# A change to a kernel

A Trainium2 kernel in Tile for eight cores. Each change is traced through the code before it is run; then its result is given, and at the end why.

## The inputs

From the reference program:

~~~python
D_MODEL = 1024
BATCH = 1
SEQ = 256
DEPTH = 2
CHUNK = 64
N_META = 16
Q_BLOCK = 128
EPS = 1e-6
ROPE_THETA = 10000.0
RET_HEADS = 4
RET_QK_DIM = 128
RET_V_DIM = 128
RET_QK_W = RET_HEADS * RET_QK_DIM
RET_WIDTH = RET_HEADS * RET_V_DIM
MLA_HEADS = 4
MLA_NOPE = 128
MLA_ROPE = 64
MLA_V = 128
MLA_Q_RANK = 256
MLA_KV_RANK = 128
MLA_WIDTH = MLA_HEADS * MLA_V
MIX_WIDTH = RET_WIDTH + MLA_WIDTH
IN_SIZES = (RET_QK_W, RET_QK_W, RET_WIDTH, RET_WIDTH, MLA_Q_RANK, MLA_KV_RANK, MLA_ROPE)
D_IN = sum(IN_SIZES)
IN_SPLITS = tuple(int(s) for s in np.cumsum(IN_SIZES)[:-1])
D_FF = 3584
N_EXPERTS = 8
TOP_K = 2
N_DENSE = (DEPTH + 1) // 2
N_MOE = DEPTH // 2
kernel_name = "hybrid_retention_mla_moe_chunk_causal"
_drawn_inputs = setup_float32
def setup_float32(seed: int = 0) -> dict:
    key = jax.random.key(0)
    ks = jax.random.split(key, 24)
    f32 = jnp.float32
    def nrm(k, shape, fan_in):
        return jax.random.normal(k, shape, f32) * (fan_in ** -0.5)
    def gain(k, shape):
        return 1.0 + 0.02 * jax.random.normal(k, shape, f32)
    return {
        "x": jax.random.normal(ks[0], (BATCH, SEQ, D_MODEL), f32),
        "meta_tokens": jax.random.normal(ks[1], (N_META, D_MODEL), f32),
        "attn_norm": gain(ks[2], (DEPTH, D_MODEL)),
        "w_in": nrm(ks[3], (DEPTH, D_MODEL, D_IN), D_MODEL),
        "q_norm": gain(ks[4], (DEPTH, MLA_Q_RANK)),
        "w_uq": nrm(ks[5], (DEPTH, MLA_Q_RANK, MLA_HEADS * (MLA_NOPE + MLA_ROPE)), MLA_Q_RANK),
        "kv_norm": gain(ks[6], (DEPTH, MLA_KV_RANK)),
        "w_ukv": nrm(ks[7], (DEPTH, MLA_KV_RANK, MLA_HEADS * (MLA_NOPE + MLA_V)), MLA_KV_RANK),
        "ret_out_gain": gain(ks[8], (DEPTH, RET_WIDTH)),
        "mla_out_gain": gain(ks[9], (DEPTH, MLA_WIDTH)),
        "w_out": nrm(ks[10], (DEPTH, MIX_WIDTH, D_MODEL), MIX_WIDTH),
        "ffn_norm": gain(ks[11], (DEPTH, D_MODEL)),
        "dense_w_gate": nrm(ks[12], (N_DENSE, D_MODEL, D_FF), D_MODEL),
        "dense_w_up": nrm(ks[13], (N_DENSE, D_MODEL, D_FF), D_MODEL),
        "dense_w_down": nrm(ks[14], (N_DENSE, D_FF, D_MODEL), D_FF),
        "router_w": nrm(ks[15], (N_MOE, D_MODEL, N_EXPERTS), D_MODEL),
        "moe_w_gate": nrm(ks[16], (N_MOE, N_EXPERTS, D_MODEL, D_FF), D_MODEL),
        "moe_w_up": nrm(ks[17], (N_MOE, N_EXPERTS, D_MODEL, D_FF), D_MODEL),
        "moe_w_down": nrm(ks[18], (N_MOE, N_EXPERTS, D_FF, D_MODEL), D_FF),
        "final_norm": gain(ks[19], (D_MODEL,)),
    }
def setup_float32(seed=0):
    import zlib
    import numpy as np
    out = dict(_drawn_inputs(seed))
    spreads = {}
    factors = {'ret_out_gain': 4.641, 'final_norm': 8.163, 'q_norm': 3.572, 'ffn_norm': 3.396}
    for name, (base, spread) in spreads.items():
        noise = np.random.default_rng([zlib.crc32(name.encode()), seed]).standard_normal(out[name].shape)
        drawn = base * np.exp(spread * noise) if base else spread * noise
        out[name] = __import__('jax').numpy.asarray(drawn.astype(out[name].dtype))
    for name, factor in factors.items():
        out[name] = (out[name] * factor).astype(out[name].dtype)
    return out
def setup_inputs():
    return {k: jnp.asarray(v).astype(jnp.bfloat16) for k, v in setup_float32(0).items()}
~~~

## The kernel

This version passes the check below. Parts that the changes do not touch are left out, as marked.

~~~python
import numpy as np
from concourse import mybir
import concourse.bass as bass
G8 = [list(range(8))]
AX = ("core_a", "core_b", "hbm")
BF, F16, F32 = mybir.dt.bfloat16, mybir.dt.float16, mybir.dt.float32
OP = mybir.AluOpType
AF = mybir.ActivationFunctionType
T = 272
NT = 256
EPS = 1e-6
CAP = 96
SLOTS = (80, 96)
TT3 = [(0, 80), (80, 96), (176, 96)]
def input_shard_spec():
    return {
        "w_out": (None, None, AX),
        "dense_w_gate": (None, None, AX),
        "dense_w_up": (None, None, AX),
        "dense_w_down": (None, AX, None),
        "moe_w_gate": (None, AX, None, None),
        "moe_w_up": (None, AX, None, None),
        "moe_w_down": (None, AX, None, None),
    }
def _chunk(p):
    return 0 if p < 16 else 1 + (p - 16) // 64
def _tables():
    pos = np.arange(T, dtype=np.float64)
# ... lines 29 to 61 left out
def math_log1p(x):
    return float(np.log1p(np.float64(x)))
def kernel(tc, ins, outs):
    nc = tc.nc
    V, S, P, PE, SY = nc.vector, nc.scalar, nc.gpsimd, nc.tensor, nc.sync
# ... lines 67 to 80 left out
    for s in range(8):
        t2_np[s, :, s] = 1
        t2_np[s, :, 8:8 + CAP] = np.arange(CAP)[None] - 4096.0
        t2_np[s, :, 104:232] = (pp[:, None] // 4 == pp[None] // 4) / 1024.0
        t2_np[s, :, 232:360] = tri.reshape(128, 256).view(np.float32)
# ... lines 86 to 93 left out
    id_d = nc.inline_tensor(np.eye(128, dtype=np.float16), name="id_tab")
    pid = nc.partition_id()
    h4 = pid % 4
    typ = pid // 4
    ndep = mybir.DependencyInfo(mybir.DependencyClass.Sync, mybir.DependencyReason.DATA)
    odep = mybir.DependencyInfo(mybir.DependencyClass.NoSync, mybir.DependencyReason.SCHED_ONLY)
    def after(d, *prev):
        for q in prev:
            tc.add_manual_dep(d.ins, q.ins.name, odep, reason="order")
        return d
    from contextlib import ExitStack
    with ExitStack() as es:
        wp = es.enter_context(tc.sbuf_pool(name="w", bufs=1))
        cp = es.enter_context(tc.sbuf_pool(name="c", bufs=1))
        bp = es.enter_context(tc.sbuf_pool(name="b", bufs=1))
        psp = es.enter_context(tc.psum_pool(name="ps", bufs=1))
        accp = es.enter_context(tc.psum_pool(name="acc", bufs=1))
        def ps(shape, dt=F32):
            return psp.tile(shape, dt, name="mm", tag="mm", bufs=6, padded_shape=None)
        def big(dt=F16, shape=(128, 8, T)):
            return bp.tile(list(shape), dt, name="big", tag="big", bufs=3)
        def t32(shape=(128, T)):
            return bp.tile(list(shape), F32, name="t32", tag="t32", bufs=6)
        def t16(shape=(128, T), dt=F16):
            return bp.tile(list(shape), dt, name="t16", tag="t16", bufs=8)
        CH = 24576
        base = 4 * CH
        w_in = [wp.tile([128, 4096], BF, name="win0", offset=base),
                wp.tile([128, 4096], BF, name="win1", offset=base + 32768)]
        wgu = wp.tile([128, 8, 896], BF, name="wgu", offset=base + 8192)
        wdn = wp.tile([128, 4, 1024], BF, name="wdn", offset=base + 24576)
        wo = [wp.tile([128, 8, 128], BF, name="wo0", offset=base + 22528),
              wp.tile([128, 8, 128], BF, name="wo1", offset=base + 40960)]
        wuq_r = [wp.tile([128, 2, 192], BF, name="wuq0", offset=base + 43008),
                 wp.tile([128, 2, 192], BF, name="wuq1", offset=base + 43776)]
        wukv_r = [wp.tile([128, 256], BF, name="wukv0", offset=base + 44544),
                  wp.tile([128, 256], BF, name="wukv1", offset=base + 45056)]
        xt = []
        x2 = ins["x"][0]
        for j, (a, n) in enumerate(TT3):
            t = wp.tile([128, 1024], BF, name=f"xt{j}", offset=3 * CH + 2048 * j)
# ... lines 135 to 138 left out
        ad.append(after(S.dma_start(out=xt[2][0:96, :], in_=x2[160:256, :]), ad[-1]))
        growA = cp.tile([16, 128], BF, name="growA")
        after(S.preload_act_table_set("natural_log_exp_and_others"), ad[-1])
        id16 = cp.tile([128, 128], F16, name="id16")
        pd = P.dma_start(out=id16[:], in_=id_d[:, :])
        pd = after(P.dma_start(out=growA[:], in_=ins["attn_norm"].rearrange("l (k p) -> (l k) p", p=128)), pd)
        def wret(l):
            return w_in[l][:].rearrange("p (k j c) -> p k j c", k=8, j=4)
        def wmla(l):
            return w_in[l][:, 0:3584].rearrange("p (k c) -> p k c", k=8)
        t1 = cp.tile([128, 672], F32, name="t1")
        qkpe = cp.tile([128, 2, T], F16, name="qkpe")
        qpe, kpe = qkpe[:, 0, :], qkpe[:, 1, :]
        dec = cp.tile([96, 3, T], F16, name="dec")
        def load_win():
            prev, nxt = list(order), []
            def nx(d):
                prev[:] = [after(d, *prev)]
            for arm in tc.Switch({mybir.EngineType.SP: SY.snap(typ)}, 2):
                prev = list(order)
                for l in range(2):
                    if arm == 0:
                        wr = ins["w_in"][l][:, 0:2048].rearrange("(k p) (j c) -> p k j c", p=128, c=512)
                        o = SY.snap(h4 * 128)
                        for j in (0, 1, 3, 2):
                            for hf in range(2):
                                ks = slice(4 * hf, 4 * hf + 4)
                                nx(SY.dma_start(out=wret(l)[:, ks, j, :], in_=wr[:, ks, j, bass.ds(o, 128)]))
                            if l == 0 and j == 1:
                                nx(SY.dma_start(out=t1[:], in_=t1_d[0, :, :]))
                            if l == 0 and j == 3:
                                nx(SY.dma_start(out=dec[:], in_=dec_d[bass.ds(SY.snap(h4), 1), :, :, :].rearrange("o p a t -> p (o a) t")))
                    else:
                        w = ins["w_in"][l].rearrange("(k p) c -> p k c", p=128)
                        for hf in range(4):
                            nx(SY.dma_start(out=wmla(l)[:, 2 * hf:2 * hf + 2, :], in_=w[:, 2 * hf:2 * hf + 2, 2048:2496]))
                        if l == 0:
                            nx(SY.dma_start(out=t1[:], in_=t1_d[1, :, :]))
# ... lines 177 to 184 left out
        grow = cp.tile([32, 128], BF, name="grow")
# ... lines 186 to 196 left out
        xo = wp.tile([128, 3, 128], BF, name="xo", offset=3 * CH + 6144)
        for j, (a, n) in enumerate(TT3):
            P.tensor_copy(xo[0:n, j, :], xt[j][0:n, bass.ds(ppid, 128)])
        idb = cp.tile([128, 128], BF, name="idb")
        V.tensor_copy(idb[:], id16[:])
        id32 = cp.tile([128, 128], F32, name="id32")
        V.tensor_copy(id32[:], id16[:])
        on8 = cp.tile([128, 128], BF, name="on8")
        V.memset(on8[:], 2.0 ** -8)
        on7 = cp.tile([128, 128], BF, name="on7")
        V.memset(on7[:], 2.0 ** -7)
        onc = cp.tile([128, 1], BF, name="onc")
        V.memset(onc[:], 1.0)
        oneps = cp.tile([8, 128], BF, name="oneps")
        V.memset(oneps[:], 2.0 ** -10)
        wz = on7[:].unsqueeze(1).to_broadcast([128, 4, 128])
        neg1 = cp.tile([1, 128], BF, name="neg1")
        V.memset(neg1[:], -1.0)
        pos1 = cp.tile([1, 128], BF, name="pos1")
        V.memset(pos1[:], 1.0)
        on16 = cp.tile([128, 1], F16, name="on16")
        V.memset(on16[:], 1.0)
        acc = [accp.tile([128, 512], F32, name=f"acc{i}") for i in range(2)]
        pend = []
        def mm(*a, **k):
            d = PE.matmul(*a, **k)
            if pend:
                after(d, pend[0])
                pend.clear()
            return d
        def warm(n, prev=None):
            for _ in range(n):
                d = PE.matmul(acc[1][:], on8[:], wz, start=True, stop=True, skip_group_check=True)
                if prev is not None:
                    after(d, prev)
                prev = d
            pend[:] = [prev]
            return prev
        def fill(n, prev):
            p = warm(n, prev)
            return p
        rs8 = [cp.tile([8, 2, T], BF, name=f"rs8{i}") for i in range(3)]
        V.memset(rs8[0][:], 0.0)
        epst = cp.tile([128, 2], F32, name="epst")
# ... lines 241 to 243 left out
        gcA = cp.tile([128, 16], F32, name="gcA")
# ... lines 245 to 249 left out
        sst = cp.tile([128, 4], F32, name="sst")
        sqj = wp.tile([128, 1024], F16, name="sqj", offset=3 * CH + 6912)
# ... lines 252 to 263 left out
        gc = cp.tile([128, 32], F32, name="gc")
        ghalf = cp.tile([128, 2], F32, name="ghalf")
        hown = cp.tile([128, T], F32, name="hown")
        hgo = cp.tile([128, T], F32, name="hgo")
        stream = []
        depth = [5]
        def sdma(o, i):
            d = after(SY.dma_start(out=o, in_=i), *order)
            order[:] = [d]
            if len(stream) >= depth[0]:
                tc.add_manual_dep(d.ins, stream[-depth[0]].ins.name, ndep, reason="pace")
            stream.append(d)
# ... lines 276 to 294 left out
        t2 = cp.tile([128, 936], F32, name="t2")
# ... lines 296 to 303 left out
        rw = cp.tile([128, 8], BF, name="rw")
        sdma(rw[:, 0:8], ins["router_w"][0][bass.ds(SY.snap(pid * 128), 128), :])
        fn8 = cp.tile([4, 256], BF, name="fn8")
# ... lines 307 to 310 left out
        WG, WU, WD = {}, {}, {}
        def load_chunk(c):
            o = (c % 6) * CH
            if c == 6:
                WG[6], WU[6], WD[6] = WG[0], WU[0], WD[0]
            else:
                new_chunk(c, o)
            for h in range(8):
                sdma(WG[c][:, h, :], mg[:, h, 512 * c:512 * c + 512])
            for h in range(8):
                sdma(WU[c][:, h, :], mu[:, h, 512 * c:512 * c + 512])
            for h in range(8):
                sdma(WD[c][:, h // 2, 512 * (h % 2):512 * (h % 2) + 512], md[:, 4 * c + h // 2, 512 * (h % 2):512 * (h % 2) + 512])
        def new_chunk(c, o):
            WG[c] = wp.tile([128, 8, 512], BF, name=f"wg{c}", offset=o)
            WU[c] = wp.tile([128, 8, 512], BF, name=f"wu{c}", offset=o + 8192)
            WD[c] = wp.tile([128, 4, 1024], BF, name=f"wd{c}", offset=o + 16384)
        for c in range(3):
            load_chunk(c)
        def rsq(dst, src, eb=0):
            S.activation(dst, src, AF.Ln, bias=epst[0:src.shape[0], eb:eb + 1])
            S.activation(dst, dst, AF.Exp, scale=-0.5)
        def bc(o, i, pat, kind="repeat"):
            with tc.collective(replica_groups=G8, shared_outs=[o], sems=1) as cc:
                (r,) = cc.sems
                inc = cc.remote_dma_broadcast_einops(o, i, remote_sem=r, **{kind: pat})
                cc.wait_inc(r, inc, acquire=[o])
        def rope_to(dst, p, sc, rows=128):
            a, b = t16(), t16()
            V.tensor_tensor(a[:], p[:], cs[:, 0, :], OP.mult)
            V.tensor_tensor(b[:], p[:], cs[:, 1, :], OP.mult)
            q = ps([128, T])
            PE.matmul(q[:], rp[:, 0, :], a[:], start=True, stop=False)
            PE.matmul(q[:], rp[:, 1, :], b[:], start=False, stop=True)
            V.tensor_tensor(dst, q[0:rows, :], sc[0:rows, :], OP.mult)
        def proj(w, hg):
            p = ps([128, T])
            for k in range(8):
                proj.last = mm(p[:], w[:, k, :], hg[:, k, :], start=(k == 0), stop=(k == 7))
            return p
        def rstd_bc(r8, prev=None):
            p = ps([128, T])
            for i in range(2):
                d = PE.matmul(p[:], oneps[:], r8[:, i, :], start=(i == 0), stop=(i == 1))
                if prev is not None:
                    after(d, prev)
            return p
        def head_out(yT, y, q0, l, typ_, extra=None):
            sq = t16(dt=BF)
            S.activation(sq[:, q0:], y[:, q0:], AF.Square)
# ... lines 361 to 371 left out
        wuq = [cp.tile([128, 2, 192], F16, name=f"wuqg{l}") for l in range(2)]
        wukv = [cp.tile([128, 256], F16, name=f"wukvg{l}") for l in range(2)]
        def fold(l, prev=None):
            for j in range(2):
                d = P.tensor_scalar(wuq[l][:, j, :], wuq_r[l][:, j, :], gc[:, 2 * l + j:2 * l + j + 1], None, OP.mult)
                if prev is not None:
                    after(d, prev)
            d = P.tensor_scalar(wukv[l][:], wukv_r[l][:], gc[:, 4 + l:5 + l], None, OP.mult)
            if prev is not None:
                after(d, prev)
        def late_setup():
            gps = ps([128, 32], BF)
            mm_t = PE.transpose(gps[:], grow[:], idb[0:32, 0:32])
            V.tensor_copy(gc[:], gps[:])
            V.tensor_scalar(ghalf[:], gc[:, 6:8], 0.5, None, OP.mult)
            ssp = ps([1, T])
            for j, (a, n) in enumerate(TT3):
                PE.transpose(ssp[:, a:a + n], sst[0:n, j:j + 1], id32[0:n, 0:n])
            V.tensor_copy(rs8[0][0:1, 0, :], ssp[:])
            V.tensor_tensor(rs8[0][0:1, 1, :], ssp[:], rs8[0][0:1, 0, :], OP.subtract)
        def late_hown():
            ops_ = ps([128, T], BF)
            for j, (a, n) in enumerate(TT3):
                PE.transpose(ops_[:, a:a + n], xo[0:n, j, :], idb[0:n, 0:n])
            S.copy(hown[:], ops_[:])
            S.activation(hgo[:], hown[:], AF.Copy, scale=gc[:, 10:11])
        def attention(l, hg, r8, yT, q0):
            with tc.If(pid < 4) as cmp:
                W = wret(l)
# ... lines 401 to 428 left out
                pt = bp.tile([96, 3, T], F16, name="pt", tag="pt", bufs=1)
# ... lines 430 to 444 left out
            with cmp.Else():
                W = wmla(l)
# ... lines 447 to 449 left out
                def cq(j):
                    p = proj(W[:, :, j * 128:(j + 1) * 128], hg)
                    V.tensor_copy(c16q[:, j, :], p[:])
                    S.activation(sqq[:, j, :], p[:], AF.Square)
                    return proj.last
# ... lines 455 to 503 left out
                sc = 192.0 ** -0.5
                qt = TT3 if q0 == 0 else [(16, 128), (144, 128)]
                mx_ = bp.tile([128, 3], BF, name="mxq", tag="mxq", bufs=1)
                mr = ps([1, T], BF)
                for i, (a_, n) in enumerate(qt):
                    ke = 80 if a_ == 0 else (176 if a_ == 16 else T)
                    sp = ps([128, T])
                    mm(sp[0:n, 0:ke], qn[:, a_:a_ + n], kn[:, 0:ke], start=True, stop=False)
                    PE.matmul(sp[0:n, 0:ke], qpe[0:69, a_:a_ + n], kpe[0:69, 0:ke], start=False, stop=True)
                    V.tensor_reduce(mx_[0:n, i:i + 1], sp[0:n, 0:ke], mybir.AxisListType.X, OP.max)
                los = [q0, 80, 144]
                sts = []
# ... lines 516 to 521 left out
                vp = ps([128, 3, 128])
                v = t16((128, 3, 128))
                warm(1, ml)
                for j, (ka, kn_) in enumerate(TT3):
                    mm(vp[0:kn_, j, :], cn[:, ka:ka + kn_], wukv[l][:, 128:256], start=True, stop=True)
                for i, (a_, n) in enumerate(qt):
                    ml = PE.transpose(mr[:, a_:a_ + n], mx_[0:n, i:i + 1], idb[0:n, 0:n])
                warm(1, ml)
                mrow = bp.tile([1, T], BF, name="row16", tag="row16", bufs=1)
                V.tensor_copy(mrow[:, q0:], mr[:, q0:])
                S.copy(v[0:80, 0, :], vp[0:80, 0, :])
                S.copy(v[0:96, 1:3, :], vp[0:96, 1:3, :])
                pt = bp.tile([96, 3, T], F16, name="pt", tag="pt", bufs=1)
                for j, (ka, kn_) in enumerate(TT3):
                    lo = los[j]
                    ml = mm(sts[j][0:kn_, lo:], neg1[:, 0:kn_], mrow[:, lo:], start=False, stop=True)
                    S.activation(pt[0:kn_, j, lo:], sts[j][0:kn_, lo:], AF.Exp, scale=sc)
                y = ps([128, T])
                sm = ps([1, T])
                for j, (ka, kn_) in enumerate(TT3):
                    lo = los[j]
                    sl = mm(sm[:, lo:], on16[0:kn_, :], pt[0:kn_, j, lo:], start=(j == 0), stop=(j == 2))
                pend[:] = [sl]
                for j, (ka, kn_) in enumerate(TT3):
                    lo = los[j]
                    ml = mm(y[:, lo:], v[0:kn_, j, :], pt[0:kn_, j, lo:], start=(j == 0), stop=(j == 2))
                sm2 = bp.tile([1, T], BF, name="row16", tag="row16", bufs=1)
                S.activation(sm2[:, q0:], sm[:, q0:], AF.Square, scale=EPS ** 0.5)
                sq = t16(dt=BF)
                S.activation(sq[:, q0:], y[:, q0:], AF.Square)
                p = ps([128, T])
                mm(p[:, q0:], pos1[:], sm2[:, q0:], start=True, stop=False)
                ml = PE.matmul(p[:, q0:], on7[:], sq[:, q0:], start=False, stop=True)
                ry = t32()
                S.activation(ry[:, q0:], p[:, q0:], AF.Ln)
                S.activation(ry[:, q0:], ry[:, q0:], AF.Exp, scale=-0.5)
                V.scalar_tensor_tensor(yT[:, q0:], y[:, q0:], gc[:, 8 + l:9 + l], ry[:, q0:], OP.mult, OP.mult)
                if l == 0:
                    fold(1)
                warm(10, ml)
                pend.clear()
        blk = {}
        def open_block(outs_, n):
            cm = tc.collective(replica_groups=G8, shared_outs=[o[:] for o in outs_], sems=n)
            blk.update(cm=cm, cc=cm.__enter__(), i=0)
        def close_block():
            blk["cm"].__exit__(None, None, None)
        def xchg(o, i, pat, kind="repeat"):
            cc = blk["cc"]
            sem = cc.sems[blk["i"]]
            blk["i"] += 1
            inc = cc.remote_dma_broadcast_einops(o, i, remote_sem=sem, **{kind: pat})
            cc.wait_inc(sem, inc, acquire=[o])
            return cc.last_trigger
        def layer_attn(l, hg, r8, q0):
            yT = bp.tile([128, T], F16, name="yT", tag="yT", bufs=1)
            attention(l, hg, r8, yT, q0)
            tq = T - q0
            yall = big(shape=(128, 8, tq))
            if l == 0:
                hg1 = wp.tile([128, 8, T], F16, name="hg1", offset=3 * CH)
                rec = wp.tile([128, 8, T], F16, name="reca", offset=3 * CH + 11136)
                hg2 = big()
                open_block([yall, hg1, rs8[1], rec, hg2, rs8[2]], 6)
                r = (hg1, rec, hg2)
            else:
                rec = big(F32, shape=(128, 8, 2, 73))
                open_block([yall, rec], 2)
                r = rec
            ysend = yT[:] if q0 == 0 else yT[:, q0:]
            xchg(yall[:], ysend, "R p f -> S p R f")
            p = ps([128, T])
            for k in range(8):
                wl = mm(p[:, 0:tq], wo[l][:, k, :], yall[:, k, :], start=(k == 0), stop=(k == 7))
            warm(2, wl)
            return p, r
        def send_h(p, gcol, r8, hg):
            pay = bp.tile([128, T], F16, name="pay16", tag="pay16", bufs=1)
            V.scalar_tensor_tensor(pay[:], p[:], gc[:, gcol:gcol + 1], hgo[:], OP.mult, OP.add)
            V.tensor_tensor(hown[:], p[:], hown[:], OP.add)
            xchg(hg[:], pay[:], "R p f -> S p R f")
            sqo = t16(dt=BF)
            S.activation(sqo[:], hown[:], AF.Square)
            sp = ps([1, T])
            warm(5, mm(sp[:], onc[:], sqo[:], start=True, stop=True))
            srow = bp.tile([1, 2, T], BF, name="srow", tag="srow", bufs=1)
            V.tensor_copy(srow[:, 0, :], sp[:])
            V.tensor_tensor(srow[:, 1, :], sp[:], srow[:, 0, :], OP.subtract)
            blk["t"] = xchg(r8[:], srow[:], "R p a f -> S (R p) a f")
            return hg
        warm(4, xlast)
        pend.clear()
        part = wp.tile([128, 8, T], F16, name="part", offset=3 * CH + 17792)
        p, (hg1, rec, hg2) = layer_attn(0, hg0, rs8[0], 0)
        hg = send_h(p, 10, rs8[1], hg1)
        S.activation(hgo[:], hown[:], AF.Copy, scale=gc[:, 13:14])
        act = wp.tile([128, 4, T], F16, name="act", offset=3 * CH + 8960)
        V.memset(act[64:128, 3, :], 0.0)
        def gu(col):
            p = ps([128, T])
            for k in range(8):
                mm(p[:], wgu[:, k, col:col + 128], hg[:, k, :], start=(k == 0), stop=(k == 7))
            return p
        rs = None
        for m in range(4):
            n = 128 if m < 3 else 64
            g = gu(128 * m if m < 3 else 768)
            if rs is None:
                rs = t32()
                rsq(rs[:], rstd_bc(rs8[1])[:])
            m1, t, m2 = t32(), t32(), t32()
            V.tensor_tensor(m1[0:n, :], g[0:n, :], rs[0:n, :], OP.mult)
            ltanh = S.activation(t[0:n, :], m1[0:n, :], AF.Tanh, scale=0.5)
            if m < 3:
                u = gu(384 + 128 * m)
                V.tensor_tensor(m2[:], u[:], rs[:], OP.mult)
            else:
                V.tensor_tensor(m2[0:n, :], g[64:128, :], rs[64:128, :], OP.mult)
            m3 = t32()
            (P if m < 3 else V).tensor_tensor(m3[0:n, :], m1[0:n, :], m2[0:n, :], OP.mult)
            V.scalar_tensor_tensor(act[0:n, m, :], t[0:n, :], 1.0, m3[0:n, :], OP.add, OP.mult)
        after(S.preload_act_table_set("natural_log_exp_and_others"), ltanh)
        dps = [None] * 8
        def down(m, ks):
            if dps[m] is None:
                dps[m] = ps([128, T])
            for k in ks:
                d = PE.matmul(dps[m][:], wdn[:, k, m * 128:(m + 1) * 128], act[:, k, :], start=(k == 0), stop=(k == 3), skip_group_check=True)
            if 3 in ks:
                if m % 2 == 0:
                    V.tensor_scalar(part[:, m, :], dps[m][:], 0.5, None, OP.mult)
                else:
                    S.mul(part[:, m, :], dps[m][:], 0.5)
            return d
        for m in range(4):
            down(m, (0, 1, 2))
        for m in range(4):
            down(m, (3,))
        for m in range(4, 8):
            d = down(m, (0, 1, 2, 3))
        warm(7, d)
        xchg(rec[:], part[:], "R p S f -> S p R f", "rearrange")
        p = ps([128, T])
        for k in range(8):
            wl = mm(p[:], id16[:], rec[:, k, :], start=(k == 0), stop=(k == 7))
        warm(2, wl)
        pin = wl
        hg = send_h(p, 13, rs8[2], hg2)
        close_block()
        depth[0] = 6
        load_chunk(3)
        depth[0] = 7
        load_chunk(4)
        p, rec = layer_attn(1, hg, rs8[2], 16)
        h16 = bp.tile([128, NT], F16, name="h16", tag="h16", bufs=1)
        V.tensor_tensor(h16[:], p[:, 0:NT], hown[:, 16:], OP.add)
        load_chunk(5)
        rwg = cp.tile([128, 8], F16, name="rwg")
        after(V.tensor_scalar(rwg[:], rw[:], gc[:, 11:12], None, OP.mult), pin)
        on1 = cp.tile([128, 1], BF, name="on1")
        V.memset(on1[:], 2.0 ** -10)
        sqo = t16((128, NT), BF)
        S.activation(sqo[:], h16[:], AF.Square)
        pay = bp.tile([128, 2, 73], F32, name="pay", tag="pay", bufs=1)
        hp = ps([128, 2, 128], F16)
        lp = ps([128, 2, 16])
        for tt in range(2):
            PE.transpose(hp[:, tt, :], h16[:, tt * 128:(tt + 1) * 128], id16[:])
            PE.matmul(lp[:, tt, 0:8], h16[:, tt * 128:(tt + 1) * 128], rwg[:], start=True, stop=True)
            rl = PE.matmul(lp[:, tt, 8:9], sqo[:, tt * 128:(tt + 1) * 128], on1[:], start=True, stop=True)
        warm(16, rl)
        S.copy(pay[:, :, 0:64].bitcast(F16), hp[:])
        V.tensor_copy(pay[:, :, 64:73], lp[:, :, 0:9])
        xchg(rec[:], pay[:], "R p a f -> S p R a f")
        close_block()
        ztan = cp.tile([1, 1], F32, name="ztan")
        lg = bp.tile([128, 2, 9], F32, name="lg", tag="lg", bufs=1)
        V.tensor_reduce(lg[:], rec[:, :, :, 64:73].rearrange("p r a e -> p a e r"), mybir.AxisListType.X, OP.add)
        r2 = bp.tile([128, 2], F32, name="r2", tag="r2", bufs=1)
        rsq(r2[:], lg[:, :, 8])
        S.activation(ztan[:], r2[0:1, 0:1], AF.Tanh)
        mx = bp.tile([128, 2, 8], F32, name="mx", tag="mx", bufs=1)
        lo_ = bp.tile([128, 2, 8], F32, name="lo_", tag="lo_", bufs=1)
        own = bp.tile([128, 2], F32, name="own", tag="own", bufs=1)
        V.tensor_tensor(lo_[:], lg[:, :, 0:8], oneh.unsqueeze(1).to_broadcast([128, 2, 8]), OP.mult)
        V.tensor_reduce(own[:], lo_[:], mybir.AxisListType.X, OP.add)
        for tt in range(2):
            V.max(mx[:, tt, :], lg[:, tt, 0:8])
        mk16 = bp.tile([128, 2], F16, name="mk16", tag="mk16", bufs=1)
# ... lines 711 to 715 left out
        pm = bp.tile([128, 2], F32, name="pm", tag="pm", bufs=1)
        V.scalar_tensor_tensor(pm[:], mk16[:], -4096.0, pp_[:], OP.mult, OP.add)
        cnt = ps([1, 1])
        for tt in range(2):
            wl = PE.matmul(cnt[:], mk16[:, tt:tt + 1], on16[:], start=(tt == 0), stop=(tt == 1))
        warm(3, wl)
        armi = cp.tile([1, 1], mybir.dt.int32, name="armi")
        al = V.tensor_scalar(armi[:], cnt[:], float(SLOTS[0]), float(CAP + 1), OP.max, OP.min)
        sel = bp.tile([128, 2, CAP], F16, name="sel", tag="sel", bufs=1)
        for tt in range(2):
            after(V.tensor_scalar(sel[:, tt, :], iot, pm[:, tt:tt + 1], r2[:, tt:tt + 1], OP.is_equal, OP.mult), al)
        gz = bp.tile([128, 2], F32, name="gz", tag="gz", bufs=1)
        gt = bp.tile([128, 2], F32, name="gt", tag="gt", bufs=1)
        fn16 = cp.tile([4, 256], F16, name="fn16")
        hrow = cp.tile([128, 256], F16, name="hrow")
        gfin = cp.tile([128, 256], F32, name="gfin")
        def gates(pin):
            after(V.tensor_scalar(gz[:], own[:], 2.0, None, OP.mult), pin)
            V.tensor_tensor(gz[:], gz[:], mx[:, :, 0], OP.subtract)
            V.tensor_tensor(gz[:], gz[:], mx[:, :, 1], OP.subtract)
            V.tensor_tensor(gz[:], gz[:], r2[:], OP.mult)
            S.activation(gt[:], gz[:], AF.Tanh, scale=0.5)
            V.tensor_scalar(gt[:], gt[:], 0.25, 0.25, OP.mult, OP.add)
            after(V.tensor_copy(fn16[:], fn8[:]), pin)
        def gates2(pin):
            gfp = ps([128, 256])
            after(PE.matmul(gfp[:], sel8, fn16[:], start=True, stop=True), pin)
            V.tensor_copy(gfin[:], gfp[:])
            hp = ps([128, 256])
            for hf in range(2):
                for tt in range(2):
                    for q in range(4):
                        PE.matmul(hp[:, 128 * hf:128 * hf + 128], eq[:, tt, q, :], rec[:, 2 * q + hf, tt, 0:64].bitcast(F16), start=(q == 0 and tt == 0), stop=(q == 3 and tt == 1))
            V.tensor_copy(hrow[:], hp[:])
        engs = [mybir.EngineType.PE, mybir.EngineType.Activation, mybir.EngineType.DVE, mybir.EngineType.SP]
        tc.switch_hint({e: pid // 8 for e in engs}, len(SLOTS) + 1, "moe")
        xg = bp.tile([128, 8, CAP], F16, name="xg", tag="xg", bufs=1)
        for q in range(4):
            xgp = ps([128, 2, CAP])
            for k in range(2):
                for tt in range(2):
                    xl = mm(xgp[:, k, :], rec[:, 2 * q + k, tt, 0:64].bitcast(F16), sel[:, tt, :], start=(tt == 0), stop=(tt == 1))
            if q == 2:
                for k in range(2):
                    S.activation(xg[:, 2 * q + k, :], xgp[:, k, :], AF.Copy, scale=gc[:, 16 + 2 * q + k:17 + 2 * q + k])
            else:
                V.tensor_tensor(xg[:, 2 * q:2 * q + 2, :], xgp[:], gc[:, 16 + 2 * q:18 + 2 * q].unsqueeze(2).to_broadcast([128, 2, CAP]), OP.mult)
        r3 = big(BF, (128, 8, 256))
        fall = big(BF, (128, 8, 256))
        wg1, wu1, wd1 = (w[1][:].rearrange("p k c -> p (k c)") for w in (WG, WU, WD))
        os_ = [wg1[:, 1024 * tt:1024 * tt + 1024] for tt in range(2)]
        def swiglu(gp, n, a2):
            th = bp.tile([128, CAP], F32, name="th", tag="th", bufs=3)
            lt = S.activation(th[:, 0:n], gp[:, 0, :], AF.Tanh, scale=0.5)
            a1 = bp.tile([128, CAP], F32, name="a1", tag="a1", bufs=3)
            V.scalar_tensor_tensor(a1[:, 0:n], th[:, 0:n], 1.0, gp[:, 0, :], OP.add, OP.mult)
            V.tensor_tensor(a2, a1[:, 0:n], gp[:, 1, :], OP.mult)
            return lt
        def gate_up(c, j, gp, x):
            for i, w in enumerate((WG[c], WU[c])):
                for k in range(8):
                    ul = PE.matmul(gp[:, i, :], w[:, k, j * 128:(j + 1) * 128], x(k), start=(k == 0), stop=(k == 7))
            return ul
        gp0 = ps([128, 2, CAP])
        gate_up(0, 0, gp0, lambda k: xg[:, k, :])
        a20 = cp.tile([128, CAP], BF, name="a20")
        swiglu(gp0, CAP, a20[:])
        def moe_fast(N):
            sgT = bp.tile([CAP, 2, 128], BF, name="sgT", tag="sgT", bufs=1)
            selg = bp.tile([128, 2, CAP], F16, name="selg", tag="selg", bufs=1)
            accv = [a[:, 0:4 * N].rearrange("p (m n) -> p m n", m=4) for a in acc]
            oT = wu1[:, 0:8 * CAP].rearrange("p (m n) -> p m n", m=8)
            oN = wu1[:, 1024:2048]
            a2s = {0: a20}
            od = [None, None]
            last = []
            def pin(d):
                if last:
                    after(d, last[0])
                    last.clear()
                return d
            def gu(f):
                c, j = divmod(f, 4)
                gp = ps([128, 2, N])
                for i, w in enumerate((WG[c], WU[c])):
                    for k in range(8):
                        ul = pin(PE.matmul(gp[:, i, :], w[:, k, j * 128:(j + 1) * 128], xg[:, k, 0:N], start=(k == 0), stop=(k == 7)))
                last[:] = [ul]
                a2s[f] = bp.tile([128, CAP], BF, name="a2", tag="a2", bufs=4)
                return ul, swiglu(gp, N, a2s[f][:, 0:N])
            def down(f):
                c, j = divmod(f, 4)
                for m in range(8):
                    d = pin(PE.matmul(accv[m // 4][:, m % 4, :], WD[c][:, j, m * 128:(m + 1) * 128], a2s[f][:, 0:N], start=(f == 0 and m % 4 == 0), stop=(f == 23), skip_group_check=True))
                last[:] = [d]
            def down_t(f):
                for h in range(2):
                    d = pin(PE.matmul(od[h][:], a2s[f][:, 0:N], WD[6][:, f - 24, 512 * h:512 * h + 512], start=False, stop=(f == 27), skip_group_check=True))
                last[:] = [d]
            for f in range(1, 28):
                if f == 6:
                    load_chunk(6)
                if f == 26:
                    od[:] = [ps([N, 512]) for _ in range(2)]
                ul, ltanh = gu(f)
                if f == 3:
                    gates(ul)
                    for tt in range(2):
                        V.tensor_scalar(selg[:, tt, 0:N], iot[:, 0:N], pm[:, tt:tt + 1], gt[:, tt:tt + 1], OP.is_equal, OP.mult)
                if f == 5:
                    gates2(ul)
                    sgp = ps([128, 2, 128], F16)
                    for tt in range(2):
                        after(PE.transpose(sgp[0:N, tt, :], selg[:, tt, 0:N], id16[:]), ul)
                    V.tensor_copy(sgT[0:N], sgp[0:N])
                if 2 <= f < 26:
                    down(f - 2)
                if f == 25:
                    for h in range(2):
                        (V.tensor_copy if h else S.copy)(oT[:, 4 * h:4 * h + 4, 0:N], accv[h])
                if f == 26:
                    for m in range(8):
                        d = pin(PE.matmul(od[m // 4][:, m % 4 * 128:m % 4 * 128 + 128], oT[:, m, 0:N], idb[:], start=(m % 4 == 0), stop=False, skip_group_check=True))
                    last[:] = [d]
                    down_t(24)
            after(S.preload_act_table_set("natural_log_exp_and_others"), ltanh)
            for f in range(25, 28):
                down_t(f)
            last.clear()
            V.tensor_copy(oN[0:N, 0:512], od[0][:])
            S.copy(oN[0:N, 512:1024], od[1][:])
            for hf in range(2):
                for tt in range(2):
                    op = ps([128, 512])
                    PE.matmul(op[:], sgT[0:N, tt, :], oN[0:N, hf * 512:hf * 512 + 512], start=True, stop=True)
                    (V.tensor_copy if (hf + tt) % 2 == 0 else S.copy)(os_[tt][:, hf * 512:(hf + 1) * 512], op[:])
        def moe_slow():
            N = NT
            sel2 = qkpe[:, :, 0:N]
            selg2 = hown[:, 0:256].bitcast(F16).rearrange("p (a n) -> p a n", a=2)
            sgT2 = hgo[:, 0:256].bitcast(BF).rearrange("p (s a t) -> p s a t", s=2, a=2)
            a2b = t1[:, 0:512].bitcast(BF).rearrange("p (j n) -> p j n", j=4)
            xs = [t32((128, 256)) for _ in range(4)]
            xv = [x[:].bitcast(F16).rearrange("p (k n) -> p k n", k=2) for x in xs]
            oacc = [bp.tile([128, 256], F32, name="t16", tag="t16", bufs=8) for _ in range(8)]
            oT2 = wd1[:, 0:2048].rearrange("p (m n) -> p m n", m=8)
            oN2 = wd1[:, 2048:4096].rearrange("p (s c) -> p s c", s=2)
            blocks = [(0, 96), (96, 96), (192, 64)]
            pm2 = bp.tile([128, 2, 3], F32, name="pm2", tag="pm2", bufs=1)
            for i, (b, n) in enumerate(blocks):
                V.tensor_scalar(pm2[:, :, i], pm[:], -float(b), None, OP.add)
            def select(dst, scale):
                for tt in range(2):
                    for i, (b, n) in enumerate(blocks):
                        V.tensor_scalar(dst[:, tt, b:b + n], iot[:, 0:n], pm2[:, tt, i:i + 1], scale[:, tt:tt + 1], OP.is_equal, OP.mult)
            select(sel2, r2)
            for k in range(8):
                xp = ps([128, N])
                for tt in range(2):
                    PE.matmul(xp[:], rec[:, k, tt, 0:64].bitcast(F16), sel2[:, tt, :], start=(tt == 0), stop=(tt == 1))
                V.tensor_scalar(xv[k // 2][:, k % 2, :], xp[:], gc[:, 16 + k:17 + k], None, OP.mult)
            for c in range(7):
                if c == 1:
                    load_chunk(6)
                for j in range(4):
                    gp = ps([128, 2, N])
                    ul = gate_up(c, j, gp, lambda k: xv[k // 2][:, k % 2, :])
                    for b, n in blocks:
                        ltanh = swiglu(gp[:, :, b:b + n], n, a2b[:, j, b:b + n])
                if c == 0:
                    gates(ul)
                    select(selg2, gt)
                if c == 1:
                    gates2(ul)
                    for st in range(2):
                        sgp = ps([128, 2, 128], F16)
                        for tt in range(2):
                            PE.transpose(sgp[:, tt, :], selg2[:, tt, st * 128:st * 128 + 128], id16[:])
                        V.tensor_copy(sgT2[:, st], sgp[:])
                for m in range(8):
                    dp = ps([128, N])
                    for j in range(4):
                        PE.matmul(dp[:], WD[c][:, j, m * 128:(m + 1) * 128], a2b[:, j, :], start=(j == 0), stop=(j == 3))
                    if c == 0:
                        V.tensor_copy(oacc[m][:], dp[:])
                    else:
                        V.tensor_tensor(oacc[m][:] if c < 6 else oT2[:, m, :], dp[:], oacc[m][:], OP.add)
            after(S.preload_act_table_set("natural_log_exp_and_others"), ltanh)
            for st in range(2):
                for h in range(4):
                    otp = ps([128, 2, 128], BF)
                    for m in range(2):
                        PE.transpose(otp[:, m, :], oT2[:, 2 * h + m, st * 128:st * 128 + 128], idb[:])
                    V.tensor_copy(oN2[:, st, 256 * h:256 * h + 256].rearrange("p (m c) -> p m c", m=2), otp[:])
            for hf in range(2):
                for tt in range(2):
                    op = ps([128, 512])
                    for st in range(2):
                        PE.matmul(op[:], sgT2[:, st, tt, :], oN2[:, st, hf * 512:hf * 512 + 512], start=(st == 0), stop=(st == 1))
                    V.tensor_copy(os_[tt][:, hf * 512:(hf + 1) * 512], op[:])
        open_block([r3, fall], 3)
        av = nc.values_load(armi[:], engines=engs, min_val=SLOTS[0], max_val=CAP + 1, skip_runtime_bounds_check_because="clamped to these bounds as it is written")
        so, ss_ = list(order), list(stream)
        for arm in tc.Switch({e: (av - (SLOTS[0] - 15)) // 16 for e in engs}, len(SLOTS) + 1, "moe"):
            order[:], stream[:] = so, ss_
            if arm < len(SLOTS):
                moe_fast(SLOTS[arm])
            else:
                moe_slow()
        hsum = ps([128, 256])
        mm(hsum[:], id16[:], hrow[:], start=True, stop=False, skip_group_check=True)
        for tt in range(2):
            xchg(r3[64 * tt:64 * tt + 64], os_[tt].rearrange("p (q c) -> p q c", q=4), "R (S a) q c -> S (a q) R c", "rearrange")
        for k in range(8):
            mm(hsum[:], idb[:], r3[:, k, :], start=False, stop=(k == 7), skip_group_check=True)
        jk = t32((128, 256))
        ss = bp.tile([128, 1], F32, name="ss", tag="ss", bufs=1)
        S.activation(jk[:], hsum[:], AF.Square, accum_out=ss[:])
        fs = ps([128, 1])
        PE.matmul(fs[:], gsum, ss[:], start=True, stop=True)
        rf = bp.tile([128, 1], F32, name="rf", tag="rf", bufs=1)
        rsq(rf[:], fs[:])
        fin = bp.tile([128, 256], BF, name="fin", tag="fin", bufs=1)
        V.scalar_tensor_tensor(fin[:], hsum[:], rf[:, 0:1], gfin[:], OP.mult, OP.mult)
        xchg(fall[:], fin[:], "R p c -> S p R c")
        close_block()
        for tt in range(2):
            (SY if tt == 0 else S).dma_start(out=out[0, tt * 128:(tt + 1) * 128, :].rearrange("(s a) (q c) -> (a q) s c", s=8, q=4), in_=fall[64 * tt:64 * tt + 64])
~~~

## The check

Each version is built for the chip and then run in the instruction-level simulator with its race detector on. The run must end, and the outputs must be finite and agree with the reference within bounds. A version can fail by a data race, a semaphore race, a deadlock, NaN or inf, wrong values, a read of memory that it has not written, or a refusal by the build. The simulator fills memory that was never written with NaN and refuses most reads of bytes that still belong to an earlier tile. Tile gives a tile its slot at its first write; tiles of one tag take their slots in the order in which the code first writes them, while other ready work may be reordered; a deadlock over slots is found when the kernel is built.

## Change 1, to the kernel above

~~~diff
--- before.py
+++ after.py
@@ -11,6 +11,7 @@
 EPS = 1e-6
 CAP = 96
 SLOTS = (80, 96)
+NE = 3
 TT3 = [(0, 80), (80, 96), (176, 96)]
 def input_shard_spec():
     return {
@@ -673,6 +674,7 @@
         depth[0] = 7
         load_chunk(4)
         p, rec = layer_attn(1, hg, rs8[2], 16)
+        engs = [mybir.EngineType.PE, mybir.EngineType.Activation, mybir.EngineType.DVE, mybir.EngineType.SP]
         h16 = bp.tile([128, NT], F16, name="h16", tag="h16", bufs=1)
         V.tensor_tensor(h16[:], p[:, 0:NT], hown[:, 16:], OP.add)
         load_chunk(5)
@@ -747,8 +749,6 @@
                     for q in range(4):
                         PE.matmul(hp[:, 128 * hf:128 * hf + 128], eq[:, tt, q, :], rec[:, 2 * q + hf, tt, 0:64].bitcast(F16), start=(q == 0 and tt == 0), stop=(q == 3 and tt == 1))
             V.tensor_copy(hrow[:], hp[:])
-        engs = [mybir.EngineType.PE, mybir.EngineType.Activation, mybir.EngineType.DVE, mybir.EngineType.SP]
-        tc.switch_hint({e: pid // 8 for e in engs}, len(SLOTS) + 1, "moe")
         xg = bp.tile([128, 8, CAP], F16, name="xg", tag="xg", bufs=1)
         for q in range(4):
             xgp = ps([128, 2, CAP])
@@ -766,27 +766,29 @@
         os_ = [wg1[:, 1024 * tt:1024 * tt + 1024] for tt in range(2)]
         def swiglu(gp, n, a2):
             th = bp.tile([128, CAP], F32, name="th", tag="th", bufs=3)
-            lt = S.activation(th[:, 0:n], gp[:, 0, :], AF.Tanh, scale=0.5)
+            lt = S.activation(th[:, 0:n], gp[0], AF.Tanh, scale=0.5)
             a1 = bp.tile([128, CAP], F32, name="a1", tag="a1", bufs=3)
-            V.scalar_tensor_tensor(a1[:, 0:n], th[:, 0:n], 1.0, gp[:, 0, :], OP.add, OP.mult)
-            V.tensor_tensor(a2, a1[:, 0:n], gp[:, 1, :], OP.mult)
+            V.scalar_tensor_tensor(a1[:, 0:n], th[:, 0:n], 1.0, gp[0], OP.add, OP.mult)
+            V.tensor_tensor(a2, a1[:, 0:n], gp[1], OP.mult)
             return lt
         def gate_up(c, j, gp, x):
             for i, w in enumerate((WG[c], WU[c])):
                 for k in range(8):
                     ul = PE.matmul(gp[:, i, :], w[:, k, j * 128:(j + 1) * 128], x(k), start=(k == 0), stop=(k == 7))
             return ul
-        gp0 = ps([128, 2, CAP])
-        gate_up(0, 0, gp0, lambda k: xg[:, k, :])
-        a20 = cp.tile([128, CAP], BF, name="a20")
-        swiglu(gp0, CAP, a20[:])
+        early = {}
+        for f in range(NE):
+            gp0 = ps([128, 2, CAP])
+            gate_up(0, f, gp0, lambda k: xg[:, k, :])
+            early[f] = t16((128, CAP), BF)
+            swiglu((gp0[:, 0, :], gp0[:, 1, :]), CAP, early[f][:])
         def moe_fast(N):
             sgT = bp.tile([CAP, 2, 128], BF, name="sgT", tag="sgT", bufs=1)
             selg = bp.tile([128, 2, CAP], F16, name="selg", tag="selg", bufs=1)
             accv = [a[:, 0:4 * N].rearrange("p (m n) -> p m n", m=4) for a in acc]
             oT = wu1[:, 0:8 * CAP].rearrange("p (m n) -> p m n", m=8)
             oN = wu1[:, 1024:2048]
-            a2s = {0: a20}
+            a2s = dict(early)
             od = [None, None]
             last = []
             def pin(d):
@@ -796,10 +798,14 @@
                 return d
             def gu(f):
                 c, j = divmod(f, 4)
-                gp = ps([128, 2, N])
+                if f < 26:
+                    gp = ps([128, 2, N])
+                    gp = (gp[:, 0, :], gp[:, 1, :])
+                else:
+                    gp = tuple(ps([128, N])[:] for _ in range(2))
                 for i, w in enumerate((WG[c], WU[c])):
                     for k in range(8):
-                        ul = pin(PE.matmul(gp[:, i, :], w[:, k, j * 128:(j + 1) * 128], xg[:, k, 0:N], start=(k == 0), stop=(k == 7)))
+                        ul = pin(PE.matmul(gp[i], w[:, k, j * 128:(j + 1) * 128], xg[:, k, 0:N], start=(k == 0), stop=(k == 7)))
                 last[:] = [ul]
                 a2s[f] = bp.tile([128, CAP], BF, name="a2", tag="a2", bufs=4)
                 return ul, swiglu(gp, N, a2s[f][:, 0:N])
@@ -812,7 +818,7 @@
                 for h in range(2):
                     d = pin(PE.matmul(od[h][:], a2s[f][:, 0:N], WD[6][:, f - 24, 512 * h:512 * h + 512], start=False, stop=(f == 27), skip_group_check=True))
                 last[:] = [d]
-            for f in range(1, 28):
+            for f in range(NE, 28):
                 if f == 6:
                     load_chunk(6)
                 if f == 26:
@@ -828,8 +834,9 @@
                     for tt in range(2):
                         after(PE.transpose(sgp[0:N, tt, :], selg[:, tt, 0:N], id16[:]), ul)
                     V.tensor_copy(sgT[0:N], sgp[0:N])
-                if 2 <= f < 26:
-                    down(f - 2)
+                for e in range(0, f - 1) if f == NE else (f - 2,):
+                    if e < 24:
+                        down(e)
                 if f == 25:
                     for h in range(2):
                         (V.tensor_copy if h else S.copy)(oT[:, 4 * h:4 * h + 4, 0:N], accv[h])
@@ -842,13 +849,16 @@
             for f in range(25, 28):
                 down_t(f)
             last.clear()
-            V.tensor_copy(oN[0:N, 0:512], od[0][:])
-            S.copy(oN[0:N, 512:1024], od[1][:])
+            for h in range(2):
+                V.tensor_copy(oN[0:N, 512 * h:512 * h + 256], od[h][:, 0:256])
+                S.copy(oN[0:N, 512 * h + 256:512 * h + 512], od[h][:, 256:512])
             for hf in range(2):
                 for tt in range(2):
                     op = ps([128, 512])
-                    PE.matmul(op[:], sgT[0:N, tt, :], oN[0:N, hf * 512:hf * 512 + 512], start=True, stop=True)
+                    wl = PE.matmul(op[:], sgT[0:N, tt, :], oN[0:N, hf * 512:hf * 512 + 512], start=True, stop=True)
                     (V.tensor_copy if (hf + tt) % 2 == 0 else S.copy)(os_[tt][:, hf * 512:(hf + 1) * 512], op[:])
+            warm(13, wl)
+            pend.clear()
         def moe_slow():
             N = NT
             sel2 = qkpe[:, :, 0:N]
@@ -881,7 +891,7 @@
                     gp = ps([128, 2, N])
                     ul = gate_up(c, j, gp, lambda k: xv[k // 2][:, k % 2, :])
                     for b, n in blocks:
-                        ltanh = swiglu(gp[:, :, b:b + n], n, a2b[:, j, b:b + n])
+                        ltanh = swiglu((gp[:, 0, b:b + n], gp[:, 1, b:b + n]), n, a2b[:, j, b:b + n])
                 if c == 0:
                     gates(ul)
                     select(selg2, gt)
@@ -913,10 +923,10 @@
                     for st in range(2):
                         PE.matmul(op[:], sgT2[:, st, tt, :], oN2[:, st, hf * 512:hf * 512 + 512], start=(st == 0), stop=(st == 1))
                     V.tensor_copy(os_[tt][:, hf * 512:(hf + 1) * 512], op[:])
-        open_block([r3, fall], 3)
+        open_block([r3, fall], 4)
         av = nc.values_load(armi[:], engines=engs, min_val=SLOTS[0], max_val=CAP + 1, skip_runtime_bounds_check_because="clamped to these bounds as it is written")
         so, ss_ = list(order), list(stream)
-        for arm in tc.Switch({e: (av - (SLOTS[0] - 15)) // 16 for e in engs}, len(SLOTS) + 1, "moe"):
+        for arm in tc.Switch({e: (av - (SLOTS[0] - 15)) // 16 for e in engs}, len(SLOTS) + 1):
             order[:], stream[:] = so, ss_
             if arm < len(SLOTS):
                 moe_fast(SLOTS[arm])
@@ -931,13 +941,18 @@
         jk = t32((128, 256))
         ss = bp.tile([128, 1], F32, name="ss", tag="ss", bufs=1)
         S.activation(jk[:], hsum[:], AF.Square, accum_out=ss[:])
+        hgf = t32((128, 256))
+        V.tensor_tensor(hgf[:], hsum[:], gfin[:], OP.mult)
         fs = ps([128, 1])
         PE.matmul(fs[:], gsum, ss[:], start=True, stop=True)
         rf = bp.tile([128, 1], F32, name="rf", tag="rf", bufs=1)
         rsq(rf[:], fs[:])
         fin = bp.tile([128, 256], BF, name="fin", tag="fin", bufs=1)
-        V.scalar_tensor_tensor(fin[:], hsum[:], rf[:, 0:1], gfin[:], OP.mult, OP.mult)
-        xchg(fall[:], fin[:], "R p c -> S p R c")
+        V.tensor_scalar(fin[:, 0:128], hgf[:, 0:128], rf[:, 0:1], None, OP.mult)
+        S.activation(fin[:, 128:256], hgf[:, 128:256], AF.Copy, scale=rf[:, 0:1])
+        for tt in range(2):
+            pt_ = slice(64 * tt, 64 * tt + 64)
+            xchg(fall[pt_], fin[pt_], "R p c -> S p R c")
         close_block()
         for tt in range(2):
             (SY if tt == 0 else S).dma_start(out=out[0, tt * 128:(tt + 1) * 128, :].rearrange("(s a) (q c) -> (a q) s c", s=8, q=4), in_=fall[64 * tt:64 * tt + 64])
~~~

### Trace

1. Hunks in order.
 - `NE = 3`: a constant.
 - `engs` is defined earlier. `tc.switch_hint(...)` is removed, and the later `tc.Switch` loses its third argument `"moe"`.
 - `swiglu` takes a pair of views instead of one three-dimensional tile.
 - Early work grows from f=0 in `a20` (pool `cp`) to f=0,1,2 in `early[f]`, tag `t16` (bufs=8).
 - `gu` keeps one `mm` tile for f<26 and takes two `[128, N]` tiles for f=26 and 27 (tag `mm`, bufs=6).
 - The loop starts at 3, and `down` runs over a list of e.
 - The `oN` copies are split by columns. `warm(13, wl)` is added on `acc[1]`.
 - The slow arm passes a pair to `swiglu`.
 - `open_block([r3, fall], 4)`.
 - The tail gains `hgf` (tag `t32`), a `fin` written by two engines, and two `fall` exchanges on partitions 0-63 and 64-127.

2. Switch and hint. Does anything still depend on the label "moe"? The printed uses were the hint and this Switch, and both are gone. `load_win` already calls `tc.Switch({...: SY.snap(typ)}, 2)` with two arguments, so the form is legal. `engs` still precedes `nc.values_load(armi[:], engines=engs, ...)`. The selector is unchanged: av=80 gives 15//16=0, 81 gives 1, 96 gives 31//16=1, 97 gives 32//16=2.

3. `early` writers. `gate_up(0, f, gp0, ...)` for f=0,1,2 reads columns `j*128` of WG[0] and WU[0], which is right because divmod(f,4)=(0,f). `xg` has all 96 columns of all 8 k written by the loop above it: q=2 through ACT and the rest through DVE. `swiglu(..., CAP, early[f][:])` writes 96 columns; the arms read `[:, 0:N]` with N of 80 or 96. Every byte read was written.

4. PSUM of the early part. `gp0` is 2*96*4 = 768 bytes, one bank. Both groups share it, but i=0 finishes its eight matmuls before i=1's `start` clears the bank's bits. Clearing leaves data intact, as the Trainium skill's PSUM page states, so the first half survives. Three such tiles out of 6 slots are each freed by `swiglu`.

5. `down` order, N=80. At f=3, `range(0, 2)` gives e=0,1; `down(0)` with `start` at m=0 and m=4 clears each acc bank once. f=4 gives e=2, f=5 gives e=3, f=14 gives e=12, f=25 gives e=23 with `stop`. f=26 and 27 give 24 and 25, dropped by `if e < 24`. Each of 0..23 is summed once. The `oT` copy at f=25 follows `down(23)` in the text and carries a data dependency on acc.

6. Tag `a2`, bufs=4. f=3 is now the first. At f=7, a fifth tile needs a2s[3]'s slot, whose reader `down(3)` was written at f=5. At the end, 24..27 are four tiles; 27 takes 23's slot, read at f=25. No cycle.

7. Does `load_chunk(6)` at f=6 overwrite chunk 0 too early? WG[0] and WU[0] are last read at f=3, WD[0] by `down(3)` at f=5, both before f=6 in the code, and WG[6] is the same tile object. The write therefore has recorded readers to wait for.

8. `mm` slots near the end. First writes run gp25, gp26a, gp26b, od0, od1, gp27a, gp27b. The od pair lives until the `oN` copies. With od0 and od1 plus two gp26 and two gp27 tiles the count is exactly 6. gp25 must leave first, and its readers are in `swiglu` for f=25, which waits for no later PE instruction. The four `op` tiles then need the gp26 and gp27 slots, whose readers need only the slots of `th`, `a1` and `a2`, or the od slots, whose readers are the copies before them. This closes without a cycle. A tile used only as `ps([128, N])[:]` is still recorded by its accesses; the pair holds both views through the `swiglu` call.

9. `t16` slots in the slow arm. `oacc` takes 8 tiles of tag `t16`, all 8 slots, all live from c=0 to c=6. Are early[0..2] still holding three of them? Their readers are `down(0)`, `down(1)`, `down(2)` in arms 0 and 1, and `moe_slow` never names `early`; it recomputes c=0, j=0..3. The Switch traces arms 0 and 1 before arm 2, so the last recorded reader of each early tile precedes the first `oacc` write. The release depends on those accessors, so eight slots can be free when arm 2 is laid out.

10. The remaining doubt in step 9 is whether the release could be held until the Switch closes, which would leave 5 slots for 8 tiles and a build deadlock. Nothing printed ties a release to the end of the Switch; a tile's release hangs on its accessors. Order across arms is already needed for `mm` slots freed in arm 1 and taken in arm 2. The doubt stays as a risk, not a finding. Slot size: `oacc` already uses 1024 bytes under this tag, so 192-byte tiles do not enlarge it.

11. `oN` copies. DVE reads columns 0-255 and ACT 256-511 of the same od bank. Overlap would be a `PSUM_COLLISION` by the Trainium skill's PSUM page. Both access the same tile, and Tile serialises two engines on one bank of one tensor. Together the halves cover 0-511 and 512-1023 of `oN`, so each `op` matmul reads written bytes.

12. `warm(13, wl)` writes `acc[1]` after its last reader, the f=25 copy of accv[1], which is recorded against that tile. `on8` and `on7` are constants in `cp`, written in setup. Nothing reads acc after this. `pend.clear()` stops an arm-local instruction from being pinned to `mm(hsum[:], ...)` outside the Switch.

13. The slow arm's `swiglu((gp[:, 0, b:b + n], gp[:, 1, b:b + n]), n, ...)` has blocks 96, 96, 64 over 256 columns; the shapes equal the removed slices. `gate_up` still gets the tile.

14. Tail arithmetic. `hgf = hsum*gfin` has one PSUM and one SBUF input, which is legal on DVE. ACT's Square of `hsum` shares that bank and the two reads are serialised. `fin` columns 0-127 come from DVE times `rf`, 128-255 from ACT Copy with a `[128,1]` fp32 scale, a form used for `xg`. The product is the old one regrouped in fp32. `jk` and `hgf` are two `t32` tiles of 6.

15. Semaphores: r3 uses indices 0 and 1, fall uses 2 and 3, total 4 as opened. Each exchange has its own semaphore and `inc`, so no increment meets another wait. `fall[pt_]` is (64, 8, 256) and `fin[pt_]` (64, 256), fitting "R p c -> S p R c". The two ranges cover all 128 partitions, and each output DMA reads the half its `acquire` names.

16. Weighing: no certain fault emerged. The riskiest new access is `oacc` in the slow arm taking slots last held by `early`; it is closed by the readers `down(e)` lying in arms traced before `moe_slow()`. If that fails, it fails as a slot deadlock at build. The next tightest is the exact six-slot use of `mm` at f=26 and 27, closed by the `swiglu` reads. The forecast is a pass.

Verdict before the run: it passes the check (chance of passing: 80 in 100).

### Result

The version deadlocked.

~~~text
concourse.bass_interp.DeadlockException: Deadlock detected!
Tile t16_3316 (needed by I-3537, InstTensorCopy from kernel.py::910) is waiting for a slot of tag 't16' (without tag= or offset=, a tile's tag is its name) of pool 'b' (bufs=8); all of that tag's slots are held by t16_1488, t16_1511, t16_1534, t16_3311, t16_3312, t16_3313, t16_3314, t16_3315.
Tile mm_3779 (needed by I-3780, InstMatmult from kernel.py::777) is waiting for a slot of tag 'mm' (without tag= or offset=, a tile's tag is its name) of pool 'ps' (bufs=6); all of that tag's slots are held by mm_3532, mm_3538, mm_3544, mm_3761, mm_3767, mm_3773.
If the tiles on a line above must be live at the same time, raise bufs= for their tag or give some of them another tag.
Core 0, ins I-3543, InstTensorCopy from kernel.py::910 deadlocked waiting for instruction I-3537, InstTensorCopy from kernel.py::910 to start in instruction I-3543
Core 0, ins I-3549, InstTensorCopy from kernel.py::910 deadlocked waiting for instruction I-3543, InstTensorCopy from kernel.py::910 to start in instruction I-3549
Core 0, ins I-3766, InstTensorTensor from kernel.py::912 deadlocked waiting for instruction I-3537, InstTensorCopy from kernel.py::910 to complete in instruction I-3766
Core 0, ins I-3772, InstTensorTensor from kernel.py::912 deadlocked waiting for instruction I-3543, InstTensorCopy from kernel.py::910 to complete in instruction I-3772
Core 0, ins I-3781, InstMatmult from kernel.py::777 deadlocked waiting for instruction I-3780, InstMatmult from kernel.py::777 to start in instruction I-3781
Core 0, ins I-3782, InstMatmult from kernel.py::777 deadlocked waiting for instruction I-3781, InstMatmult from kernel.py::777 to start in instruction I-3782
Core 0, ins I-3783, InstMatmult from kernel.py::777 deadlocked wait
~~~

## Trying a fix

Step 9 lets the eight `oacc` tiles follow the early ones; the message refutes it. `t16_1488`, `t16_1511` and `t16_1534` are the tiles that the changed line `early[f] = t16((128, CAP), BF)` makes before the Switch. `down` reads them in the fast arms, and their slots are not free in the slow arm. There `t16_3311` to `t16_3315` are `oacc[0]` to `oacc[4]`, so `t16_3316`, the sixth, finds 3 + 5 = 8 slots taken. Its copy I-3537 at line 910 never starts, the later copies queue behind it, and the undrained `dp` tiles leave `mm_3779` of line 777 no slot. The message is cut after I-3783. The early values need bytes outside `t16`. One `t32` tile holds all three: 576 bytes in an existing slot, whereas `cp` tiles would add SBUF.

~~~diff
--- before.py
+++ after.py
@@ -778,9 +778,10 @@
             return ul
         early = {}
+        a2e = t32((128, NE * CAP // 2))[:].bitcast(BF).rearrange("p (f n) -> p f n", f=NE)
         for f in range(NE):
             gp0 = ps([128, 2, CAP])
             gate_up(0, f, gp0, lambda k: xg[:, k, :])
-            early[f] = t16((128, CAP), BF)
-            swiglu((gp0[:, 0, :], gp0[:, 1, :]), CAP, early[f][:])
+            early[f] = a2e[:, f, :]
+            swiglu((gp0[:, 0, :], gp0[:, 1, :]), CAP, early[f])
         def moe_fast(N):
             sgT = bp.tile([CAP, 2, 128], BF, name="sgT", tag="sgT", bufs=1)
~~~

With no early tile in `t16`, all eight slots are free for `oacc`, and the `mm` wait disappears with its cause. The `t32` tag now carries one early tile plus four `xs` in the slow arm, 5 of 6; `jk` and `hgf` come after the join. The 576 bytes fit a 1088-byte slot, so SBUF does not grow. The three slices are disjoint. What remains is a fault in the split exchanges or the fast tail that the deadlock hid. Chance of passing: 85 in 100.

The patched version passed the check.

The run confirms that the deadlock went once the early values left `t16`. The patch cures the fault and keeps what the change set out to do: the three early blocks f=0, 1 and 2 remain. It gives up one `t32` slot through the Switch, leaving five, of which `moe_slow` takes four. No other printed tag shows the same excess. The run tested all other hunks together, so it proves none of them singly.

## Why change 1 failed

The deciding rule comes from the message: a tile written before the Switch and read in some arms keeps its slot in an arm that never reads it. That the slot returns only at the join is likely. Before the change, `a20` had a place of its own in pool `cp`, so no `t16` tile was live across the Switch and `moe_slow` had the whole tag for `oacc`.

On a chip. The build stops while the instructions are being ordered, so no program exists and nothing reaches a chip.

The trace in hindsight. Step 9 went wrong: "The Switch traces arms 0 and 1 before arm 2, so the last recorded reader of each early tile precedes the first `oacc` write." Tracing order was taken for execution order. Arms are alternatives: when arm 2 runs, no `down(e)` has run, and printed `moe_slow` has nothing that could free an early tile.

Step 10 named the outcome, "5 slots for 8 tiles and a build deadlock", then left it as a risk because nothing printed tied a release to the end of the Switch. Its support fails too: the `mm` tiles freed in arm 1 are allocated inside that arm, whereas `early` is allocated before the Switch. Counting the `t16` tiles live across the Switch against `bufs=8` would have shown the excess. The patched version passes that count in both tags: eight of eight in `t16`, five of six in `t32`.

Step 16 repeated step 9's reason to call the `oacc` access closed, and so forecast a pass. Steps 6 and 8 recount correctly; the `mm` line in the message belongs to the slow arm, not to f=26 and 27.

To carry over. When a change makes a tile live across a Switch under a shared tag, add it to that tag's simultaneously live tiles in every arm, including an arm that never reads it. A reader in one arm frees no slot for another.
